# Engine rebalancing: norm accumulation, gated-linear-attention level masks and memory softmax scaling move between engines, and the mixed-output reload is issued earlier

A Trainium2 kernel in Tile, reviewed for correctness before it was run.

## The reference

~~~python
import jax, jax.numpy as jnp
from jax import lax
import numpy as np
D_MODEL = 1024
BATCH = 1
SEQ = 1024
DEPTH = 2
N_A = DEPTH // 2
N_B = DEPTH - N_A
MEM_LEN = 256
MEM_HEADS = 4
MEM_DH = D_MODEL // (2 * MEM_HEADS)
MEM_WIDTH = MEM_HEADS * MEM_DH
GLA_HEADS = 4
GLA_DV = D_MODEL // (2 * GLA_HEADS)
GLA_DK = GLA_DV // 2
GLA_QK = GLA_HEADS * GLA_DK
GLA_V = GLA_HEADS * GLA_DV
GLA_RANK = 16
GLA_TAU = 16.0
GLA_CHUNK = 64
NSA_HEADS = 8
NSA_GROUPS = 2
NSA_HPG = NSA_HEADS // NSA_GROUPS
NSA_DH = D_MODEL // (2 * NSA_HEADS)
NSA_WIDTH = NSA_HEADS * NSA_DH
KV_WIDTH = NSA_GROUPS * NSA_DH
CMP_BLOCK = 32
CMP_STRIDE = 16
CMP_HIDDEN = 256
SEL_BLOCK = 64
SEL_TOPN = 16
WINDOW = 512
Q_BLOCK = 128
FFN_DIM = ((8 * D_MODEL // 3 + 127) // 128) * 128
CONV_WIDTH = 3
EPS = 1e-6
A_PROJ = 2 * GLA_QK + 2 * GLA_V + GLA_RANK + MEM_WIDTH
B_PROJ = NSA_WIDTH + 3 * NSA_HEADS + MEM_WIDTH
SHARED_KV_PROJ = 6 * KV_WIDTH
kernel_name = 'yoco_gla_nsa_hybrid'
F32 = jnp.float32
def rmsnorm(x, g):
    xf = x.astype(F32)
    y = xf * lax.rsqrt(jnp.mean(xf * xf, axis=-1, keepdims=True) + EPS)
    return y.astype(x.dtype) * g
def split_cols(z, widths):
    idx = [int(i) for i in np.cumsum(widths)[:-1]]
    return jnp.split(z, idx, axis=-1)
def masked_softmax(s, mask):
    s = jnp.where(mask, s.astype(F32), -jnp.inf)
    m = jnp.max(s, axis=-1, keepdims=True)
    m = jnp.where(jnp.isfinite(m), m, 0.0)
    e = jnp.exp(s - m)
    return e / jnp.maximum(jnp.sum(e, axis=-1, keepdims=True), 1e-30)
def alibi_slopes(n):
    return jnp.exp2(-8.0 * jnp.arange(1, n + 1, dtype=F32) / n)
def mem_attend(mq, mem_k, mem_v):
    B, T, _ = mq.shape
    qh = mq.reshape(B, T, MEM_HEADS, MEM_DH) * (MEM_DH ** -0.5)
    s = jnp.einsum('bthd,bmhd->bhtm', qh, mem_k)
    p = jax.nn.softmax(s.astype(F32), axis=-1).astype(mem_v.dtype)
    return jnp.einsum('bhtm,bmhd->bthd', p, mem_v).reshape(B, T, MEM_WIDTH)
def gla_chunked(q, k, v, log_a):
    B, T, H, DK = q.shape
    DV = v.shape[-1]
    C = GLA_CHUNK
    NC = T // C
    def chunks(a):
        return a.astype(F32).reshape(B, NC, C, H, a.shape[-1]).transpose(1, 0, 3, 2, 4)
    causal = jnp.tril(jnp.ones((C, C), dtype=bool))[:, :, None]
    def step(S, inp):
        qc, kc, vc, gc = inp
        b = jnp.cumsum(gc, axis=2)
        b_last = b[:, :, -1:, :]
        o_inter = jnp.einsum('bhtd,bhde->bhte', qc * jnp.exp(b), S)
        decay = jnp.exp(jnp.where(causal, b[:, :, :, None, :] - b[:, :, None, :, :], -jnp.inf))
        attn = jnp.einsum('bhtd,bhsd,bhtsd->bhts', qc, kc, decay)
        o = o_inter + jnp.einsum('bhts,bhse->bhte', attn, vc)
        S = jnp.exp(b_last[:, :, 0, :])[..., None] * S + jnp.einsum('bhsd,bhse->bhde', kc * jnp.exp(b_last - b), vc)
        return S, o
    S0 = jnp.zeros((B, H, DK, DV), F32)
    _, o = lax.scan(step, S0, (chunks(q), chunks(k), chunks(v), chunks(log_a)))
    return o.transpose(1, 0, 3, 2, 4).reshape(B, T, H, DV)
def gla_layer_mix(h, mem_k, mem_v, w_in, w_alpha, b_alpha, g_head, w_out):
    B, T, _ = h.shape
    q, k, v, r, alr, mq = split_cols(h @ w_in, [GLA_QK, GLA_QK, GLA_V, GLA_V, GLA_RANK, MEM_WIDTH])
    q = q.reshape(B, T, GLA_HEADS, GLA_DK) * (GLA_DK ** -0.5)
    k = k.reshape(B, T, GLA_HEADS, GLA_DK)
    v = v.reshape(B, T, GLA_HEADS, GLA_DV)
    log_a = jax.nn.log_sigmoid((alr @ w_alpha + b_alpha).astype(F32)) / GLA_TAU
    log_a = log_a.reshape(B, T, GLA_HEADS, GLA_DK)
    o = gla_chunked(q, k, v, log_a).astype(h.dtype)
    o = rmsnorm(o, g_head).reshape(B, T, GLA_V) * jax.nn.silu(r)
    m = mem_attend(mq, mem_k, mem_v)
    return jnp.concatenate([o, m], axis=-1) @ w_out
def compress_blocks(a, pe, w1, w2):
    B, T, G, DH = a.shape
    n_sub = CMP_BLOCK // CMP_STRIDE
    sub = a.reshape(B, T // CMP_STRIDE, CMP_STRIDE, G, DH)
    ncmp = T // CMP_STRIDE - n_sub + 1
    blocks = jnp.concatenate([sub[:, i:i + ncmp] for i in range(n_sub)], axis=2)
    blocks = blocks + pe[:, None, :]
    flat = blocks.transpose(0, 1, 3, 2, 4).reshape(B, ncmp, G, CMP_BLOCK * DH)
    return jax.nn.gelu(flat @ w1) @ w2
def nsa_shared_kv(x, g_kv, w_kv, pe_k, pe_v, w_ck1, w_ck2, w_cv1, w_cv2):
    B, T, _ = x.shape
    kv = (rmsnorm(x, g_kv) @ w_kv).reshape(B, T, 6, NSA_GROUPS, NSA_DH)
    k_c, v_c, k_s, v_s, k_w, v_w = [kv[:, :, i] for i in range(6)]
    return (compress_blocks(k_c, pe_k, w_ck1, w_ck2), compress_blocks(v_c, pe_v, w_cv1, w_cv2),
            k_s, v_s, k_w, v_w)
def selection_overlap(ncmp, ns):
    cs = jnp.arange(ncmp) * CMP_STRIDE
    ss = jnp.arange(ns) * SEL_BLOCK
    ov = jnp.minimum(cs[:, None] + CMP_BLOCK, ss[None, :] + SEL_BLOCK) - jnp.maximum(cs[:, None], ss[None, :])
    return jnp.clip(ov, 0, None).astype(F32) / CMP_BLOCK
def nsa_attend(q, gates, k_cmp, v_cmp, k_slc, v_slc, k_win, v_win):
    B, T, H, DH = q.shape
    G, HPG = NSA_GROUPS, NSA_HPG
    nqb = T // Q_BLOCK
    ncmp = k_cmp.shape[1]
    ns = T // SEL_BLOCK
    n_sel = min(SEL_TOPN, ns)
    slope = alibi_slopes(H).reshape(G, HPG)[None, None, :, :, None]
    cmp_end = jnp.arange(ncmp) * CMP_STRIDE + CMP_BLOCK - 1
    overlap = selection_overlap(ncmp, ns)
    def to_blocks(a):
        return a.reshape(B, ns, SEL_BLOCK, G, DH).transpose(0, 3, 1, 2, 4)
    ks_b, vs_b = to_blocks(k_slc), to_blocks(v_slc)
    pad = ((0, 0), (WINDOW, 0), (0, 0), (0, 0))
    kw_pad, vw_pad = jnp.pad(k_win, pad), jnp.pad(v_win, pad)
    gather = jax.vmap(jax.vmap(lambda blocks, ix: blocks[ix]))
    sel_off = jnp.arange(SEL_BLOCK)
    win_off = jnp.arange(Q_BLOCK + WINDOW)
    blk = jnp.arange(ns)
    def one_block(inp):
        qi, gi, bi = inp
        t = bi * Q_BLOCK + jnp.arange(Q_BLOCK)
        dist_c = (t[:, None] - cmp_end[None, :])
        s = jnp.einsum('bqghd,bngd->bqghn', qi, k_cmp).astype(F32) - slope * dist_c.astype(F32)[None, :, None, None, :]
        p_c = masked_softmax(s, (dist_c >= 0)[None, :, None, None, :])
        o_c = jnp.einsum('bqghn,bngd->bqghd', p_c.astype(v_cmp.dtype), v_cmp)
        cur = t // SEL_BLOCK
        imp = jnp.einsum('bqghn,nj->bqgj', p_c, overlap)
        valid = (blk[None, :] <= cur[:, None])[None, :, None, :]
        forced = ((blk[None, :] == 0) | (blk[None, :] == cur[:, None]) | (blk[None, :] == cur[:, None] - 1))[None, :, None, :]
        imp = jnp.where(forced, jnp.inf, jnp.where(valid, imp, -jnp.inf))
        _, idx = lax.top_k(imp, n_sel)
        idx = idx.transpose(0, 2, 1, 3)
        kg = gather(ks_b, idx).reshape(B, G, Q_BLOCK, n_sel * SEL_BLOCK, DH)
        vg = gather(vs_b, idx).reshape(B, G, Q_BLOCK, n_sel * SEL_BLOCK, DH)
        pos = (idx[..., None] * SEL_BLOCK + sel_off).reshape(B, G, Q_BLOCK, n_sel * SEL_BLOCK)
        dist_s = (t[None, None, :, None] - pos).transpose(0, 2, 1, 3)[:, :, :, None, :]
        s = jnp.einsum('bqghd,bgqsd->bqghs', qi, kg).astype(F32) - slope * dist_s.astype(F32)
        p_s = masked_softmax(s, dist_s >= 0)
        o_s = jnp.einsum('bqghs,bgqsd->bqghd', p_s.astype(vg.dtype), vg)
        start = bi * Q_BLOCK
        kw = lax.dynamic_slice_in_dim(kw_pad, start, Q_BLOCK + WINDOW, axis=1)
        vw = lax.dynamic_slice_in_dim(vw_pad, start, Q_BLOCK + WINDOW, axis=1)
        kpos = start - WINDOW + win_off
        dist_w = t[:, None] - kpos[None, :]
        mask_w = ((dist_w >= 0) & (dist_w < WINDOW) & (kpos >= 0)[None, :])[None, :, None, None, :]
        s = jnp.einsum('bqghd,bkgd->bqghk', qi, kw).astype(F32) - slope * dist_w.astype(F32)[None, :, None, None, :]
        p_w = masked_softmax(s, mask_w)
        o_w = jnp.einsum('bqghk,bkgd->bqghd', p_w.astype(vw.dtype), vw)
        return gi[..., 0:1] * o_c + gi[..., 1:2] * o_s + gi[..., 2:3] * o_w
    qb = q.reshape(B, nqb, Q_BLOCK, G, HPG, DH).transpose(1, 0, 2, 3, 4, 5)
    gb = gates.reshape(B, nqb, Q_BLOCK, G, HPG, 3).transpose(1, 0, 2, 3, 4, 5).astype(q.dtype)
    out = lax.map(one_block, (qb, gb, jnp.arange(nqb)))
    return out.transpose(1, 0, 2, 3, 4, 5).reshape(B, T, H * DH)
def nsa_layer_mix(h, shared, mem_k, mem_v, w_in, w_out):
    B, T, _ = h.shape
    q, gl, mq = split_cols(h @ w_in, [NSA_WIDTH, 3 * NSA_HEADS, MEM_WIDTH])
    q = q.reshape(B, T, NSA_HEADS, NSA_DH) * (NSA_DH ** -0.5)
    gates = jax.nn.sigmoid(gl.reshape(B, T, NSA_HEADS, 3))
    o = nsa_attend(q, gates, *shared)
    m = mem_attend(mq, mem_k, mem_v)
    return jnp.concatenate([o, m], axis=-1) @ w_out
def conv_ffn(h, w_up, conv_w, conv_b, w_down):
    T = h.shape[1]
    a, b = jnp.split(h @ w_up, 2, axis=-1)
    a_pad = jnp.pad(a, ((0, 0), (CONV_WIDTH - 1, 0), (0, 0)))
    a = sum(a_pad[:, j:j + T] * conv_w[j] for j in range(CONV_WIDTH)) + conv_b
    return (jax.nn.silu(a) * b) @ w_down
def setup_inputs(seed: int = 0) -> dict:
    key = jax.random.key(seed)
    ks = jax.random.split(key, 26)
    def nrm(k, shape, scale):
        return jax.random.normal(k, shape, F32) * scale
    def gain(k, shape):
        return 1.0 + 0.02 * jax.random.normal(k, shape, F32)
    D = D_MODEL
    return {
        'x': nrm(ks[0], (BATCH, SEQ, D), 1.0),
        'mem': nrm(ks[1], (BATCH, MEM_LEN, D), 1.0),
        'g_mix': gain(ks[2], (DEPTH, D)),
        'g_ffn': gain(ks[3], (DEPTH, D)),
        'g_mem': gain(ks[4], (DEPTH, D)),
        'w_mem_kv': nrm(ks[5], (DEPTH, D, 2 * MEM_WIDTH), D ** -0.5),
        'w_up': nrm(ks[6], (DEPTH, D, 2 * FFN_DIM), D ** -0.5),
        'conv_w': nrm(ks[7], (DEPTH, CONV_WIDTH, FFN_DIM), CONV_WIDTH ** -0.5),
        'conv_b': nrm(ks[8], (DEPTH, FFN_DIM), 0.01),
        'w_down': nrm(ks[9], (DEPTH, FFN_DIM, D), FFN_DIM ** -0.5),
        'a_w_in': nrm(ks[10], (N_A, D, A_PROJ), D ** -0.5),
        'a_w_alpha': nrm(ks[11], (N_A, GLA_RANK, GLA_QK), GLA_RANK ** -0.5),
        'a_b_alpha': nrm(ks[12], (N_A, GLA_QK), 0.01),
        'a_g_head': gain(ks[13], (N_A, GLA_DV)),
        'a_w_out': nrm(ks[14], (N_A, GLA_V + MEM_WIDTH, D), (GLA_V + MEM_WIDTH) ** -0.5),
        'g_kv': gain(ks[15], (D,)),
        'w_kv': nrm(ks[16], (D, SHARED_KV_PROJ), D ** -0.5),
        'pe_k': nrm(ks[17], (CMP_BLOCK, NSA_DH), 0.1),
        'pe_v': nrm(ks[18], (CMP_BLOCK, NSA_DH), 0.1),
        'w_ck1': nrm(ks[19], (CMP_BLOCK * NSA_DH, CMP_HIDDEN), (CMP_BLOCK * NSA_DH) ** -0.5),
        'w_ck2': nrm(ks[20], (CMP_HIDDEN, NSA_DH), CMP_HIDDEN ** -0.5),
        'w_cv1': nrm(ks[21], (CMP_BLOCK * NSA_DH, CMP_HIDDEN), (CMP_BLOCK * NSA_DH) ** -0.5),
        'w_cv2': nrm(ks[22], (CMP_HIDDEN, NSA_DH), CMP_HIDDEN ** -0.5),
        'b_w_in': nrm(ks[23], (N_B, D, B_PROJ), D ** -0.5),
        'b_w_out': nrm(ks[24], (N_B, NSA_WIDTH + MEM_WIDTH, D), (NSA_WIDTH + MEM_WIDTH) ** -0.5),
        'g_final': gain(ks[25], (D,)),
    }
def reference(x, mem, g_mix, g_ffn, g_mem, w_mem_kv, w_up, conv_w, conv_b, w_down,
              a_w_in, a_w_alpha, a_b_alpha, a_g_head, a_w_out,
              g_kv, w_kv, pe_k, pe_v, w_ck1, w_ck2, w_cv1, w_cv2,
              b_w_in, b_w_out, g_final):
    B, M, _ = mem.shape
    shared = None
    for l in range(DEPTH):
        if l == N_A:
            shared = nsa_shared_kv(x, g_kv, w_kv, pe_k, pe_v, w_ck1, w_ck2, w_cv1, w_cv2)
        mkv = (rmsnorm(mem, g_mem[l]) @ w_mem_kv[l]).reshape(B, M, 2, MEM_HEADS, MEM_DH)
        mem_k, mem_v = mkv[:, :, 0], mkv[:, :, 1]
        h = rmsnorm(x, g_mix[l])
        if l < N_A:
            x = x + gla_layer_mix(h, mem_k, mem_v, a_w_in[l], a_w_alpha[l], a_b_alpha[l], a_g_head[l], a_w_out[l])
        else:
            j = l - N_A
            x = x + nsa_layer_mix(h, shared, mem_k, mem_v, b_w_in[j], b_w_out[j])
        x = x + conv_ffn(rmsnorm(x, g_ffn[l]), w_up[l], conv_w[l], conv_b[l], w_down[l])
    return rmsnorm(x, g_final)
_drawn_inputs = setup_inputs
def setup_inputs(seed=0):
    import zlib
    import numpy as np
    out = dict(_drawn_inputs(seed))
    spreads = {}
    factors = {'g_mix': 2.741,
     'g_ffn': 2.956,
     'g_mem': 8.0,
     'conv_b': 8.0,
     'a_b_alpha': 8.0,
     'a_g_head': 5.801,
     'g_kv': 8.0,
     'pe_k': 8.0,
     'pe_v': 23.076,
     'g_final': 7.853}
    for name, (base, spread) in spreads.items():
        noise = np.random.default_rng([zlib.crc32(name.encode()), seed]).standard_normal(out[name].shape)
        drawn = base * np.exp(spread * noise) if base else spread * noise
        out[name] = __import__('jax').numpy.asarray(drawn.astype(out[name].dtype))
    for name, factor in factors.items():
        out[name] = (out[name] * factor).astype(out[name].dtype)
    return out
~~~

## The kernel before

This version passed the check below.

Parts that the change does not touch are left out, as marked.

~~~python
from contextlib import ExitStack
import concourse.bass as bass
import concourse.tile as tile
from concourse import mybir
from concourse._compat import with_exitstack
F32 = mybir.dt.float32
F32R = mybir.dt.float32r
U8 = mybir.dt.uint8
AF = mybir.ActivationFunctionType
ALU = mybir.AluOpType
AX = mybir.AxisListType
P = 128
D = 1024
KT = 8
T = 1024
HT = 512
NF = 22
EPS = 1e-6
NEG = -1e30
LEVELS = (64, 32, 16, 8, 4, 2, 1)
C_MIX, C_FFN, C_MEM, C_KV, C_FIN, C_HEAD = 0, 16, 32, 48, 56, 64
C_CW = 65
C_CB = C_CW + 2 * NF * 3
C_ALL = C_CB + 2 * NF
K_ID, K_U, K_S, K_W, K_C = 0, 128, 256, 1280, 1920
K_ALL = 2104
# ... lines 27 to 53 left out
):
    nc = tc.nc
    cp = ctx.enter_context(tc.tile_pool(name="cp", bufs=1))
    wp = ctx.enter_context(tc.tile_pool(name="wp", bufs=1))
    sp = ctx.enter_context(tc.tile_pool(name="sp", bufs=4))
    pp = ctx.enter_context(tc.tile_pool(name="pp", bufs=8, space=bass.MemoryType.PSUM))
    dp = ctx.enter_context(tc.tile_pool(name="dp", bufs=1, space=bass.MemoryType.DRAM))
# ... lines 61 to 64 left out
    def U(dt=F32, s="u"):
        return wp.tile([P, HT], dt, tag="u", name=nm(s), bufs=14)
    def V(dt=F32, s="v"):
        return wp.tile([P, 2 * HT], dt, tag="v", name=nm(s), bufs=32)
    def PS(s="ps"):
        return pp.tile([P, HT], F32, tag="ps", name=nm(s))
    def S(shape, dt=F32, s="s", bufs=4):
        return sp.tile(list(shape), dt, tag=s, name=nm(s), bufs=bufs)
# ... lines 73 to 99 left out
    cs = cp.tile([P, C_ALL], F32, name="cs")
    nc.scalar.dma_start(cs, cst)
    idu = cp.tile([P, 2 * P], F32, name="idu")
    ident = idu[:, K_ID : K_ID + P]
    umat = idu[:, K_U : K_U + P]
    on_d = cp.tile([P, P], F32, name="on_d")
    nc.vector.memset(on_d, 1.0 / D)
    on_h = cp.tile([P, P], F32, name="on_h")
    nc.vector.memset(on_h, 1.0 / P)
    epsc = cp.tile([P, 1], F32, name="epsc")
    nc.vector.memset(epsc, EPS)
    onec = cp.tile([P, 1], F32, name="onec")
    nc.vector.memset(onec, 1.0)
    LN_EXP = "natural_log_exp_and_others"
    nc.scalar.preload_act_table_set(LN_EXP)
    def follow(n, after, reason):
        tc.add_manual_dep(
# ... lines 117 to 125 left out
    def wrl(s, n=1024):
        return wp.tile([P, n], F32R, tag="wrl", name=nm(s), bufs=6)
    def wraw(src, n=1024, s="w", gain=None):
        raw = wp.tile([P, n], F32, tag="raw", name=nm(s), bufs=4)
# ... lines 130 to 133 left out
    last_raw = [None]
    def scaled(raw, c, k, eng=None):
        rv = raw.rearrange("p (k c) -> p k c", k=k)
        g = cs[:, c : c + k].unsqueeze(2).broadcast_to(list(rv.shape))
        (eng or nc.vector).tensor_tensor(rv, rv, g, ALU.mult)
    def wload(src, n=1024, s="w", gain=None):
        return wsplit(wraw(src, n, s, gain), n, s)
    def wsplit(raw, n=1024, s="w"):
        wr, wl = wrl(s + "r", n), wrl(s + "l", n)
        nc.scalar.activation(wr, raw, AF.Copy)
        nc.vector.tensor_tensor(wl, raw, f(wr), ALU.subtract)
        return wr, wl
    def kc(t):
        return t.rearrange("p (k c) -> p k c", k=KT)
    def wtile(src, s="w", gain=None, eng=None):
        wr, wl = wload(src, n=src.shape[-1], s=s, gain=None if gain is None else (gain, KT, eng))
        return tuple(t.rearrange("p (k c) -> p k c", c=P) for t in (wr, wl))
    def projg(ps, w, h):
# ... lines 152 to 162 left out
    def packed(src, n, s, gain=None, after=None):
        raw = S([P, 256], s="praw", bufs=1)[:, : KT * n]
        d = nc.gpsimd.dma_start(raw, src)
        if after is not None:
            follow(d, after, "order")
        if gain is not None:
            scaled(raw, gain, KT)
        w = wrl(s)
        nc.gpsimd.memset(f(w), 0.0)
        rv = raw.rearrange("p (k c) -> p k c", k=KT)
        wv = kc(w)
        nc.scalar.activation(wv[:, :, 0:n], rv, AF.Copy)
        nc.vector.tensor_tensor(wv[:, :, 32 : 32 + n], rv, f(w).rearrange("p (k c) -> p k c", k=KT)[:, :, 0:n], ALU.subtract)
        return wv
    def packed_proj(ps, w, h):
        for k in range(KT):
            hr, hl = h[k]
            mm(ps, w[:, k, :], hr, start=(k == 0), stop=False)
            mm(ps, w[:, k, :], hl, start=False, stop=(k == KT - 1))
    def rl_into(r, l, src, scale=None):
        if scale is None:
            nc.scalar.activation(r, src, AF.Copy)
            nc.vector.tensor_tensor(l, src, f(r), ALU.subtract)
        else:
            nc.scalar.activation(r, src, AF.Copy, scale=scale)
            nc.vector.scalar_tensor_tensor(l, src, scale, f(r), ALU.mult, ALU.subtract)
    def rl(src, scale=None, s="rl"):
        t = V(F32R, s)
        r, l = t[:, :HT], t[:, HT:]
        rl_into(r, l, src, scale)
        return r, l
    def inv_rms(ms, n, y=None, a=None):
        y = U(s="rs") if y is None else y
        a = U(s="rt") if a is None else a
        nc.scalar.activation(a[:, :n], ms, AF.Ln, bias=epsc)
        nc.scalar.activation(y[:, :n], a[:, :n], AF.Exp, scale=-0.5)
        nc.vector.scalar_tensor_tensor(a[:, :n], ms, EPS, y[:, :n], ALU.add, ALU.mult)
        nc.vector.tensor_tensor(a[:, :n], a[:, :n], y[:, :n], ALU.mult)
        nc.vector.tensor_scalar(a[:, :n], a[:, :n], -0.5, 1.5, ALU.mult, ALU.add)
        nc.vector.tensor_tensor(y[:, :n], y[:, :n], a[:, :n], ALU.mult)
        return y
    class Norm:
        def __init__(self, width=HT, pool=True):
            self.eng = (nc.gpsimd if pool else nc.vector, nc.vector)
            self.acc = [None, None]
            self.n = 0
            self.w = width
        def square(self, xt, s):
            t = U(s=s)[:, : self.w]
            nc.scalar.activation(t, xt, AF.Square)
            return t
        def add(self, xt):
            j = self.n % 2
            self.n += 1
            if self.acc[j] is None:
                self.acc[j] = self.square(xt, "nacc")
            else:
                sq = self.square(xt, "nsq")
                self.eng[j].tensor_tensor(self.acc[j], self.acc[j], sq, ALU.add)
        def add_last(self, xt):
            self.acc.append(self.square(xt, "nsq"))
        def done(self):
            ms = PS("ms")[:, : self.w]
            if len(self.acc) == 2:
                nc.vector.tensor_tensor(self.acc[1], self.acc[1], self.acc[0], ALU.add)
                self.acc = self.acc[1:]
            n = len(self.acc)
            for j in range(n):
                mm(ms, on_d, self.acc[j], start=(j == 0), stop=(j == n - 1))
            return inv_rms(ms, self.w)
        def by_token(self):
            n = self.w // P
            pt = PS("mst")
            for c in range(n):
                for j, a in enumerate(self.acc):
                    mm(
                        pt[:, c : c + 1],
                        a[:, c * P : (c + 1) * P],
                        on_d[:, 0:1],
                        start=(j == 0),
                        stop=(j == len(self.acc) - 1),
                    )
            return inv_rms(pt[:, :n], n, S([P, 4], s="rst", bufs=3), S([P, 4], s="rtt", bufs=2))
    def gained(get, rs, gc, h, odd=(1, 3, 5, 7)):
        for k in range(KT):
            hf = U(s="hf")
            eng = nc.gpsimd if k in odd else nc.vector
            eng.tensor_tensor(hf, get(k), rs, ALU.mult)
            h.append(rl(hf, None if gc is None else col(gc + k), s="h"))
            yield 1.0
    def normed(norm, get, gc, h):
        yield from gained(get, norm.done(), gc, h)
    def reload(src, half, eng=None):
        def get(k):
            t = U(s="xre")
            (eng or nc.sync).dma_start(t, src[k, :, hs(half)])
            return t
        return get
    class MemKV:
        def __init__(self, l):
            self.l = l
        def load(self, eng):
            M = 256
# ... lines 266 to 271 left out
            for j in range(4):
                eng.dma_start(self.xm[j], mem[:, 2 * j : 2 * j + 2, :])
            self.h = []
            for j in range(4):
# ... lines 276 to 281 left out
        def square(self, eng):
            M = 256
            acc = self.acc = U(s="macc")
            for j in range(4):
                nc.scalar.activation(self.xm[j], self.xm[j], AF.Square)
                for i in range(2):
                    sq = self.xm[j][:, i * M : (i + 1) * M]
                    if j == 0 and i == 0:
                        eng.tensor_tensor(acc[:, :M], sq, self.xm[j][:, M:], ALU.add)
                    elif j > 0:
                        eng.tensor_tensor(acc[:, :M], acc[:, :M], sq, ALU.add)
        def norm(self):
            M = 256
            acc = self.acc
            ms = PS("mms")
            mm(ms[:, :M], on_d, acc[:, :M], start=True, stop=True)
            for m in range(2):
                mm(ms[:, M + m : M + m + 1], acc[:, m * P : (m + 1) * P], on_d[:, 0:1], start=True, stop=True)
            self.rs = inv_rms(ms[:, : M + 2], M + 2)
        def project(self):
            M = 256
# ... lines 303 to 336 left out
            for m in range(2):
                self.V.append(rl(pv[m], scale=self.rs[:, M + m : M + m + 1], s="mV"))
    om_d = dp.tile([KT, P, T], F32, name="om_d")
    x_r = dp.tile([KT, P, T], F32, name="x_r")
    gb_d = dp.tile([NF // 2, 7, P, HT], F32, name="gb_d")
    PRE = 6
    h_d = dp.tile([4, P, HT], F32, name="h_d")
    pre_d = dp.tile([2 * PRE, P, HT], F32, name="pre_d")
    BLK = ("B11", "T1", "B21", "B22", "T2", "T3", "T4")
    DOWN = ((4, "T4"), (1, "B11"), (6, "T2"), (2, "B21"), (7, "T3"), (5, "T1"), (3, "B22"))
    class MemHead:
        def __init__(self, mkv, hd, half):
            self.mkv, self.hd, self.half = mkv, hd, half
        def query(self, w, h, rs):
            pq = PS("mq")
# ... lines 352 to 355 left out
        def scores(self):
            M = 256
            hd = self.hd
            qr, ql = self.q
            kr, kl = (t[:, (hd % 2) * M : (hd % 2 + 1) * M] for t in self.mkv.K[hd // 2])
            mn = S([P, 4], s="mmn", bufs=3)
            sm = S([P, 4], s="msm", bufs=3)
            pt = V(s="mp")
            for j in range(2):
                ps = PS("msc")
                for i in range(2):
                    t = 2 * j + i
                    o = ps[:, i * M : (i + 1) * M]
                    a, b = qr[:, t * P : (t + 1) * P], ql[:, t * P : (t + 1) * P]
                    mm(o, a, kr, start=True, stop=False)
                    mm(o, a, kl, start=False, stop=False)
                    mm(o, b, kr, start=False, stop=True)
                nc.vector.tensor_reduce(
                    mn[:, 2 * j : 2 * j + 2], ps.rearrange("p (t m) -> p t m", t=2), axis=AX.X, op=ALU.min
                )
                for i in range(2):
                    t = 2 * j + i
                    nc.scalar.activation(
                        pt[:, t * M : (t + 1) * M],
                        ps[:, i * M : (i + 1) * M],
                        AF.Exp,
                        bias=mn[:, t : t + 1],
                        scale=-1.0,
                        accum_out=sm[:, t : t + 1],
                    )
            rc = S([P, 4], s="mrc", bufs=3)
            nc.vector.reciprocal(rc, sm)
            for t in range(4):
                sl = slice(t * M, (t + 1) * M)
                nc.vector.tensor_scalar(pt[:, sl], pt[:, sl], rc[:, t : t + 1], None, ALU.mult)
            self.pt = pt
        def turn(self):
            M = 256
            pxs = []
            for m in range(2):
                px = PS("mpt")
                for t in range(4):
                    c = t * M + m * P
                    nc.tensor.transpose(px[:, t * P : (t + 1) * P], self.pt[:, c : c + P], ident)
                pxs.append(rl(px, s="mpT"))
            self.pxs = pxs
        def value(self):
            hd, half = self.hd, self.half
            po = PS("mo")
            for m in range(2):
                pr, pl = self.pxs[m]
                vr, vl = (a[:, hd * P : (hd + 1) * P] for a in self.mkv.V[m])
                mm(po, vr, pr, start=(m == 0), stop=False)
                mm(po, vl, pr, start=False, stop=False)
                mm(po, vr, pl, start=False, stop=(m == 1))
            o = U(s="mof")
            nc.scalar.activation(o, po, AF.Copy)
            nc.gpsimd.dma_start(om_d[4 + hd, :, hs(half)], o)
    class Attend:
        def __init__(self, n):
            self.heads = []
            order = [("scores", 0), ("scores", 1)]
# ... lines 418 to 426 left out
        def rest(self):
            while self.order:
                self.step()
                yield 1.2
    def mem_query(mkv, jobs, att, rs, gain=None):
        for hd, wsrc, hh in jobs:
            w = wtile(wsrc, "wmq", gain)
            for half, h in hh:
                m = MemHead(mkv, hd, half)
                yield from m.query(w, h, rs[half])
                att.heads.append(m)
    def beside(dense, att, first, every):
        for n, y in enumerate(dense):
            yield y
            if n >= first and (n - first) % every == 0 and att.order:
                att.step()
                yield 1.2
    xs = [None] * KT
    def om_prep(half, om):
        get = reload(om_d, half)
        for k in range(KT):
# ... lines 448 to 461 left out
    def second_half(op, wsrc, xsrc, nn, gc):
        om = []
        def prep():
            yield 6.0
            yield from om_prep(1, om)
        weave((op, 5.2 * KT), (prep(), 10.0 + 6.0))
        B = {}
        weave(
            (out_proj(wsrc, 1, xsrc, nn[1], om), 41.0),
            (blocks0(nn[0], gc, B), 20.0),
        )
        return B, blocks1(nn[1], gc, B)
    def scaled_x(half, rs, gc, ks_):
        for k in ks_:
# ... lines 476 to 501 left out
        for j in range(4):
            B[7].append(rl(lo[j][:, b], s="B"))
        yield "67"
        for j in range(4):
            tt(lo[j][:, b], hi[j][:, b], lo[j][:, a], ALU.subtract)
            tt(hi[j][:, a], hi[j][:, a], lo[j][:, a], ALU.subtract)
            B[5].append(rl(lo[j][:, b], s="B"))
        yield "5"
        for j in range(4):
            B[4].append(rl(hi[j][:, a], s="B"))
        yield "4"
        for j in range(4):
            t = U(s="hre")
            nc.sync.dma_start(t, h_d[j])
            B[3].append(rl(t, s="B"))
        yield "3"
    wal = cp.tile([65, 256], F32, name="wal")
    umask = cp.tile([P, len(LEVELS), 64], U8, name="umask")
    ind = cp.tile([P, 2], F32, name="ind")
    nc.vector.memset(ind, 0.0)
    for p in range(2):
        nc.vector.memset(ind[p * 64 : p * 64 + 64, p : p + 1], 1.0)
    def mix_a():
        mkv = MemKV(0)
        state = [None]
        last_x = [None]
        def stats(half, h=None):
            n = Norm(pool=False)
            tvs = []
            for k2 in range(4):
                t = V(s="x0")
                tv = t.rearrange("p (k t) -> p k t", k=2)
                if half == 0:
                    for i in range(2):
                        last_x[0] = nc.sync.dma_start(tv[:, i, :], x[2 * k2 + i, :, hs(half)])
                        if k2 + i == 0:
                            w0.append(wraw(a_w[2], s="wqk"))
                else:
                    nc.gpsimd.dma_start(tv, x[2 * k2 : 2 * k2 + 2, :, hs(half)].rearrange("k p t -> p k t"))
                tvs.append(tv)
            for k2, tv in enumerate(tvs):
                for i in range(2):
                    if h is not None:
                        h.append(rl(tv[:, i, :], col(C_MIX + 2 * k2 + i), s="h"))
                        if k2 + i == 0:
                            w0[0] = wsplit(w0[0], s="wqk")
                        yield 1.0
            for k2, tv in enumerate(tvs):
                for i in range(2):
                    n.add(tv[:, i, :])
                    yield 0.5
            yield 2.0
            rs[half] = n.done()
            rst[half] = n.by_token()
            yield 1.0
        def second_x(h):
            get = reload(x, 1, nc.gpsimd)
            for k in range(KT):
                h.append(rl(get(k), col(C_MIX + k), s="h"))
                yield 1.0
        def qkv_a(half, h, after=None):
# ... lines 563 to 582 left out
            nc.vector.tensor_tensor(aT[0:64, :], pa[0:64, :], rs[half][0:64, :], ALU.mult)
            nc.gpsimd.memset(aT[64:65, :], 1.0)
            yield 3.5
            pv = [PS("gv") for _ in range(4)]
# ... lines 587 to 599 left out
            for c2 in range(2):
                v = V(s="vt")
                for i in range(2):
                    c = 2 * c2 + i
                    nc.scalar.activation(v[:, hs(i)], pv[c], AF.Copy, scale=rst[half][:, c : c + 1])
                    vt.append(v[:, hs(i)])
            self_out.append((kt, qt, vt, aT))
# ... lines 607 to 620 left out
        def gla(half, kt, qt, vt, aT, sr):
            A = [V(s="A") for _ in range(2)]
# ... lines 623 to 626 left out
            for j in range(2):
# ... lines 628 to 632 left out
                nc.scalar.activation(ej, pz, AF.Abs)
                nc.scalar.activation(ej, ej, AF.Exp, scale=-1.0)
                nc.scalar.activation(ej, ej, AF.Ln, bias=onec)
                nc.vector.scalar_tensor_tensor(la[:, hs(j)], pz, 0.0, ej, ALU.min, ALU.subtract)
# ... lines 637 to 640 left out
            dd = S([P, 16], s="dd", bufs=2)
            nc.scalar.activation(dd, pd[:, 0:16], AF.Copy)
            yield 0.9
            b = V(s="b")
            for j in range(2):
                pb = PS("b")
                for i in range(4):
                    o = j * HT + i * P
                    mm(pb[:, i * P : (i + 1) * P], la[:, o : o + P], umat, start=True, stop=True)
                nc.scalar.activation(b[:, hs(j)], pb, AF.Copy)
                yield 0.9
            def lev(L):
                d = V(s="dec")
                bv = b.rearrange("p (k u l) -> p k u l", u=2, l=L)
                dv = d.rearrange("p (k u l) -> p k u l", u=2, l=L)
                n = 2 * HT // (2 * L)
                end = bv[:, :, 0, L - 1 : L].broadcast_to([P, n, L])
                nc.vector.tensor_tensor(dv[:, :, 0, :], end, bv[:, :, 0, :], ALU.subtract)
                nc.vector.tensor_tensor(dv[:, :, 1, :], bv[:, :, 1, :], end, ALU.subtract)
                nc.scalar.activation(d, d, AF.Exp)
                z = V(s="z")
                nc.gpsimd.memset(z, 0.0)
                tv = kt.rearrange("p (k u l) -> p k u l", u=2, l=L)
                nc.vector.tensor_tensor(dv[:, :, 0, :], dv[:, :, 0, :], tv[:, :, 0, :], ALU.mult)
                for p in range(2):
                    pr = slice(p * 64, p * 64 + 64)
                    zv = z[pr].rearrange("p (o q k l) -> p o q k l", q=2, k=64 // L, l=L)[:, :, p]
                    d5 = d[pr].rearrange("p (o k u l) -> p o k u l", o=8, u=2, l=L)[:, :, :, 1, :]
                    q5 = qt[pr].rearrange("p (o k u l) -> p o k u l", o=8, u=2, l=L)[:, :, :, 1, :]
                    (nc.vector, nc.gpsimd)[p].tensor_tensor(zv, d5, q5, ALU.mult)
                return d, z.rearrange("p (o q) -> p o q", o=8)
            ready = [lev(LEVELS[0]), lev(LEVELS[1])]
            yield 0.9
            for j in range(2):
                nc.vector.tensor_tensor(
                    blocks(A[j], P),
                    ident.unsqueeze(1).broadcast_to([P, 8, P]),
                    dd[:, 8 * j : 8 * j + 8].unsqueeze(2).broadcast_to([P, 8, P]),
                    ALU.mult,
                )
            for n, L in enumerate(LEVELS):
                if n + 2 < len(LEVELS):
                    ready.append(lev(LEVELS[n + 2]))
                d, z = ready[n]
                pl = [PS("lev") for _ in range(2)]
                for j in range(2):
                    for i in range(4):
                        o = 4 * j + i
                        mm(
                            pl[j][:, i * P : (i + 1) * P],
                            d[:, o * P : (o + 1) * P],
                            z[:, o, :],
                            start=True,
                            stop=True,
                        )
                    nc.vector.copy_predicated(
                        A[j].rearrange("p (h k u l) -> p h k u l", h=8, u=2, l=L)[:, :, :, 1, :],
# ... lines 698 to 712 left out
            for j in range(2):
                pk = PS("kdT")
                for i in range(4):
                    o = j * HT + i * P
                    nc.tensor.transpose(pk[:, i * P : (i + 1) * P], kd[:, o : o + P], ident)
                nc.scalar.activation(kT[:, hs(j)], pk, AF.Copy)
                yield 0.5
            for j in range(2):
# ... lines 721 to 777 left out
                for p in range(2):
                    sq = U(s="gsq")
                    nc.scalar.activation(sq, po[p], AF.Square)
                    ms = PS("gms")
                    mm(ms, on_h, sq, start=True, stop=True)
                    yield 0.9
                    a = U(s="grs")
                    nc.scalar.activation(a, ms, AF.Ln, bias=epsc)
                    nc.scalar.activation(a, a, AF.Exp, scale=-0.5)
                    nc.scalar.activation(sq, a, AF.Square)
                    nc.vector.scalar_tensor_tensor(sq, ms, EPS, sq, ALU.add, ALU.mult)
                    nc.vector.tensor_scalar(sq, sq, -0.5, 1.5, ALU.mult, ALU.add)
                    nc.vector.scalar_tensor_tensor(a, po[p], col(C_HEAD), a, ALU.mult, ALU.mult)
                    nc.vector.tensor_tensor(a, a, sq, ALU.mult)
                    for hp in range(2):
                        hd = 2 * hp + p
# ... lines 794 to 796 left out
                        t0 = half * HT + j * 256
                        nc.gpsimd.dma_start(
                            om_d[hd, :, t0 : t0 + 256].rearrange("p (c t) -> p c t", c=2), av
                        )
        nn = [Norm(), Norm()]
        self_out = []
        h = [[], []]
# ... lines 804 to 806 left out
        drain(take(st, 16))
        follow(nc.gpsimd.dma_start(idu, kst[:, : 2 * P]), last_x[0], "order")
        follow(nc.gpsimd.dma_start(wal, w_alpha), last_x[0], "order")
        mf = U(s="mskf")
        follow(nc.gpsimd.dma_start(mf[:, :448], msk), last_x[0], "order")
        nc.gpsimd.tensor_copy(umask, mf[:, :448].rearrange("p (l u) -> p l u", u=64))
        qa = qkv_a(0, h[0], last_x[0])
        drain(take(qa, 8))
        drain(st)
        mkv.load(nc.sync)
        weave((qa, 38.0), (stats(1), 12.0))
        om0 = []
        op0 = out_proj(a_wo, 0, x, nn[0], om0)
        for half in range(2):
            sr = []
            def fill():
                jobs = [(hd, a_w[8 + hd], [(half, h[half])]) for hd in range(4)]
                if half == 0:
                    yield from mkv.project()
                yield from gate_gen(half, h[half], sr)
                att = Attend(4)
                if half == 0:
                    both = blend(
                        (mem_query(mkv, jobs, att, rs), 21.0), (later(15.0, second_x(h[1])), 15.0 + 10.0)
                    )
                    yield from beside(both, att, 4, 3)
                    yield from beside(qkv_a(1, h[1]), att, 0, 3)
                else:
                    yield from beside(mem_query(mkv, jobs, att, rs), att, 4, 3)
                    yield from beside(om_prep(0, om0), att, 3, 5)
                    yield from beside(take(op0, 16), att, 0, 3)
                yield from att.rest()
            weave((gla(half, *self_out[half], sr), (40.0, 36.0)[half]), (fill(), (132.0, 84.0)[half]))
        return second_half(op0, a_wo, x, nn, C_FFN)
    x_d = dp.tile([KT, P, T], F32, name="x_d")
    def ffn(l, blocks_, after):
        B, rest = blocks_
        segs = [(0, HT), (HT, HT)]
        ends = segs if l == 0 else [(0, HT), (HT, HT // 2), (HT + HT // 2, HT // 2)]
        nn = [Norm(w, False) for _, w in ends]
        silu = [None]
        ring = {}
        def slot(what, n, make):
            if what not in ring:
                ring[what] = [make() for _ in range(n)]
                turn[what] = 0
            turn[what] += 1
            return ring[what][turn[what] % n]
        turn = {}
        def either(n):
            if "A" not in ring:
                ring["A"] = [(V(F32R, "Ah"), V(F32R, "Al")) for _ in range(2)]
            return ring["A"][n]
        def raws():
            return [wp.tile([P, 1024], F32, tag="raw", name=nm("wu"), bufs=4) for _ in range(2)]
        class Up:
            def __init__(self, i, early):
                self.i, self.early = i, early
                self.A = {}
                self.s1 = None
            def load(self):
                self.raw = slot("raw", 2, raws)
                for k, t in enumerate(self.raw):
                    nc.sync.dma_start(t[:, :HT], w_up[l, self.i, :, hs(k)])
                    nc.sync.dma_start(t[:, HT:], w_up[l, NF + self.i, :, hs(k)])
            def split(self, keys, src, hi, lo, past=None):
                a = nc.scalar.activation(hi, src, AF.Copy)
                b = nc.vector.tensor_tensor(lo, src, f(hi), ALU.subtract)
                if past is not None:
# ... lines 876 to 887 left out
            def sums(self):
                (a0, b0), (a1, b1) = ((t[:, hs(0)], t[:, hs(1)]) for t in self.raw)
                tt = nc.gpsimd.tensor_tensor
                tt(b1, b0, b1, ALU.add)
                tt(b0, a0, b0, ALU.subtract)
# ... lines 893 to 906 left out
            def pre(self):
# ... lines 908 to 913 left out
                t = U(s="a0")
                nc.scalar.activation(t, self.X, AF.Copy)
                nc.scalar.dma_start(pre_d[2 * self.i + 1], t)
            def again(self):
# ... lines 918 to 920 left out
            def p1(self):
                self.X = PS("fx")
                self.product(self.X, 1, True, True)
                self.s1 = U(s="s1")
                self.kept = nc.scalar.activation(self.s1, self.X, AF.Copy)
            def p2(self):
                self.product(self.X, 2, False, True)
# ... lines 928 to 949 left out
            def taps(self, src, edge):
                cw = C_CW + (l * NF + self.i) * 3
                c = U(s="fc")
                nc.scalar.activation(c, src, AF.Identity, bias=col(C_CB + l * NF + self.i), scale=col(cw + 2))
                for tap, sh in ((1, 1), (0, 2)):
                    nc.vector.scalar_tensor_tensor(
# ... lines 956 to 962 left out
            def taps0(self):
                self.edge = S([P, 2], s="edge", bufs=3)
                nc.scalar.activation(self.edge, self.X[:, HT - 2 :], AF.Copy)
                self.c = [self.taps(self.X, None)]
            def act0(self):
# ... lines 968 to 1065 left out
        NP = NF // 2
# ... lines 1067 to 1071 left out
        AHEAD, READY = 6, 3
# ... lines 1073 to 1092 left out
        def operand(i):
# ... lines 1094 to 1118 left out
            if len(b_ring) < 3:
                b_ring.append(wp.tile([P, 1024], F32R, tag="raw", name=nm("db"), bufs=4))
# ... lines 1121 to 1124 left out
            for t, ring_, k in ((src, a_ring, 4), (raw_ring[i % AHEAD], b_ring, 3)):
                w = ring_[i % k]
                nc.scalar.activation(w[:, hs(0)], t, AF.Copy)
                b = tt(w[:, hs(1)], t, f(w)[:, hs(0)], ALU.subtract)
                made = made or b
# ... lines 1130 to 1147 left out
        def done(k, half):
            if l == 0:
                nc.scalar.dma_start(x_d[k, :, hs(half)], xs[k][:, hs(half)])
            for norm, (t0, w) in zip(nn, ends):
                if t0 // HT == half:
                    xv = xs[k][:, t0 : t0 + w]
# ... lines 1154 to 1161 left out
        def evac(r, m, ps):
# ... lines 1163 to 1165 left out
            elif r == 1:
                s1[m] = U(s="ds")
                nc.scalar.activation(s1[m], ps, AF.Copy)
            elif r == 6:
                tt(s1[m], ps, s1[m], ALU.add)
# ... lines 1171 to 1194 left out
        TAIL = 3
        def down():
# ... lines 1197 to 1228 left out
            end_ = len(steps) - 1
            segs_ = [(t0 - HT, w) for t0, w in ends if t0 >= HT]
            bank = ps["B"]
            for t0, w in segs_:
                c = slice(t0, t0 + w)
                for m in range(4):
# ... lines 1235 to 1237 left out
                    tt(xv, bank[m][:, c], xv, ALU.add)
                    norm = nn[[e[0] for e in ends].index(HT + t0)]
                    if l == 0:
                        nc.scalar.dma_start(x_d[m, :, hs(1)], xv)
# ... lines 1242 to 1248 left out
        drain(take(d, 5 * NP + 1))
        return after(d, nn, ends)
    def after_ffn0(d, nn, segs=None):
        rs, rst = [None] * 2, [None] * 2
        def take_x(half, ks_):
# ... lines 1254 to 1256 left out
        def norm(half):
            rs[half] = nn[half].done()
            rst[half] = nn[half].by_token()
            yield 0.5
        hh = [[None] * KT, [None] * KT]
# ... lines 1262 to 1272 left out
    def mix_b(second, h, rs, rst):
        G_KV, G_B = C_KV, C_MIX + 8
# ... lines 1275 to 1279 left out
        pe_t = S([P, 2, 16], s="pe", bufs=1)
        nc.gpsimd.dma_start(pe_t, pe)
        ckt = [[V(s="ck") for _ in range(2)] for _ in range(2)]
        for pair in ckt:
            for t in pair:
                nc.gpsimd.memset(t, 0.0)
        def comp_in(kind, half, ps):
            t = U(s="kcs")
            nc.vector.tensor_tensor(t, ps, rs[half], ALU.mult)
            pv = t.rearrange("p (m j) -> p j m", j=16)
            for jh in range(2):
# ... lines 1291 to 1293 left out
                for g in range(2):
                    gr = slice(g * 64, g * 64 + 64)
                    nc.scalar.activation(ck[0:64, :, g, 32 * half : 32 * half + 32], pv[gr, js, :], AF.Copy)
                    nc.scalar.activation(
                        ck[64:128, :, g, 32 * half - 1 + m0 : 32 * half + 31], pv[gr, js, m0:], AF.Copy
                    )
                if half == 1:
                    cv = ckt[kind][jh].rearrange("p (j n) -> p j n", j=8)
                    pb = pe_t[:, kind, js].unsqueeze(2).broadcast_to([P, 8, P])
                    nc.vector.tensor_tensor(cv, cv, pb, ALU.add)
        wkc = [wtile(kv_w[kind], "wkc", G_KV, nc.gpsimd) for kind in range(2)]
        wg = packed(b_wg, 24, "wg", G_B)
        gsb = []
# ... lines 1307 to 1317 left out
        weave((front(0), 14.0), (second, 9.0))
        mkv = MemKV(1)
        mkv.load(nc.sync)
        drain(front(1))
        mkv.square(nc.vector)
        c2 = S([P, 256], s="praw", bufs=1).rearrange("p (k c) -> p k c", k=2)
        nc.gpsimd.dma_start(c2, w_c2)
        fold = cp.tile([64, 24], F32, name="fold")
        nc.vector.tensor_tensor(fold, ident[0:64, 0:24], ident[0:64, 32:56], ALU.add)
        ope = cp.tile([P, 8, 24], F32, name="ope")
# ... lines 1328 to 1332 left out
        nc.vector.tensor_scalar(opf, pg[:, :192], -87.0, None, ALU.max)
        nc.scalar.activation(opf, opf, AF.Exp, scale=-1.0)
        nc.vector.tensor_scalar(opf, opf, 1.0, None, ALU.add)
        hid = [S([P, 2, P], s="state", bufs=2) for i in range(2)]
# ... lines 1337 to 1401 left out
        kss = wp.tile([P, 1024], F32, tag="wrl", name=nm("kss"), bufs=6)
        ksw = wp.tile([P, 1024], F32, tag="raw", name=nm("ksw"), bufs=4)
# ... lines 1404 to 1455 left out
        class Unit:
            def __init__(self, u, qt):
                self.u, self.qt = u, qt
            def first(self):
# ... lines 1460 to 1467 left out
                for i in range(2):
# ... lines 1469 to 1475 left out
                    self.sc.append((ss, sw))
                    def bias(ps, ap, out, init, acc):
                        nc.vector.tensor_tensor_reduce(out, ps, ap, -slope, init, ALU.add, ALU.min, acc)
                    for br, (t, n) in enumerate(((ss, qt + 1), (sw, nw))):
# ... lines 1480 to 1526 left out
            def second(self):
# ... lines 1528 to 1565 left out
                LAG, RUN = 3, 2
# ... lines 1567 to 1616 left out
    def finish(seg, nrm):
# ... lines 1618 to 1620 left out
        for k in range(KT):
# ... lines 1622 to 1635 left out
            yield 1.0
    def after_ffn1(d, nn, segs):
        drain(take(d, 5))
        weave((finish(segs[0], nn[0]), 9.0), (take(d, 10), 27.0))
# ... lines 1640 to 1718 left out
def kernel(**inputs):
# ... lines 1720 to 1727 left out
    for name, a in laid.items():
        arrays[f"in_{name}_dram"] = a
        args.append(nc.dram_tensor(f"in_{name}_dram", a.shape, _mybir.dt.from_np(a.dtype), kind="ExternalInput").ap())
    args.append(nc.dram_tensor("out_0_dram", (KT, P, T), _mybir.dt.float32, kind="ExternalOutput").ap())
# ... lines 1732 to 1737 left out
~~~

## The change

The change takes elementwise work off GpSimd and evens out the load on VectorE and ScalarE. All `Norm` accumulation and both halves of the masked query product in `lev` now run on VectorE. The layer-0 memory softmax is normalised on ScalarE with a per-partition scale. The reload and hi/lo split of the first half's mixed output, `om_prep(0, om0)`, is issued before the second half's memory queries, so that `op0` finds its operands ready.

~~~diff
--- before.py
+++ after.py
@@ -201,10 +201,9 @@
         nc.vector.tensor_scalar(a[:, :n], a[:, :n], -0.5, 1.5, ALU.mult, ALU.add)
         nc.vector.tensor_tensor(y[:, :n], y[:, :n], a[:, :n], ALU.mult)
         return y
     class Norm:
-        def __init__(self, width=HT, pool=True):
-            self.eng = (nc.gpsimd if pool else nc.vector, nc.vector)
+        def __init__(self, width=HT):
             self.acc = [None, None]
             self.n = 0
             self.w = width
         def square(self, xt, s):
@@ -217,9 +216,9 @@
             if self.acc[j] is None:
                 self.acc[j] = self.square(xt, "nacc")
             else:
                 sq = self.square(xt, "nsq")
-                self.eng[j].tensor_tensor(self.acc[j], self.acc[j], sq, ALU.add)
+                nc.vector.tensor_tensor(self.acc[j], self.acc[j], sq, ALU.add)
         def add_last(self, xt):
             self.acc.append(self.square(xt, "nsq"))
         def done(self):
             ms = PS("ms")[:, : self.w]
@@ -386,9 +385,12 @@
             rc = S([P, 4], s="mrc", bufs=3)
             nc.vector.reciprocal(rc, sm)
             for t in range(4):
                 sl = slice(t * M, (t + 1) * M)
-                nc.vector.tensor_scalar(pt[:, sl], pt[:, sl], rc[:, t : t + 1], None, ALU.mult)
+                if self.mkv.l == 0:
+                    nc.scalar.activation(pt[:, sl], pt[:, sl], AF.Copy, scale=rc[:, t : t + 1])
+                else:
+                    nc.vector.tensor_scalar(pt[:, sl], pt[:, sl], rc[:, t : t + 1], None, ALU.mult)
             self.pt = pt
         def turn(self):
             M = 256
             pxs = []
@@ -525,9 +527,9 @@
         mkv = MemKV(0)
         state = [None]
         last_x = [None]
         def stats(half, h=None):
-            n = Norm(pool=False)
+            n = Norm()
             tvs = []
             for k2 in range(4):
                 t = V(s="x0")
                 tv = t.rearrange("p (k t) -> p k t", k=2)
@@ -666,9 +668,9 @@
                     pr = slice(p * 64, p * 64 + 64)
                     zv = z[pr].rearrange("p (o q k l) -> p o q k l", q=2, k=64 // L, l=L)[:, :, p]
                     d5 = d[pr].rearrange("p (o k u l) -> p o k u l", o=8, u=2, l=L)[:, :, :, 1, :]
                     q5 = qt[pr].rearrange("p (o k u l) -> p o k u l", o=8, u=2, l=L)[:, :, :, 1, :]
-                    (nc.vector, nc.gpsimd)[p].tensor_tensor(zv, d5, q5, ALU.mult)
+                    nc.vector.tensor_tensor(zv, d5, q5, ALU.mult)
                 return d, z.rearrange("p (o q) -> p o q", o=8)
             ready = [lev(LEVELS[0]), lev(LEVELS[1])]
             yield 0.9
             for j in range(2):
@@ -831,10 +833,10 @@
                     )
                     yield from beside(both, att, 4, 3)
                     yield from beside(qkv_a(1, h[1]), att, 0, 3)
                 else:
+                    yield from om_prep(0, om0)
                     yield from beside(mem_query(mkv, jobs, att, rs), att, 4, 3)
-                    yield from beside(om_prep(0, om0), att, 3, 5)
                     yield from beside(take(op0, 16), att, 0, 3)
                 yield from att.rest()
             weave((gla(half, *self_out[half], sr), (40.0, 36.0)[half]), (fill(), (132.0, 84.0)[half]))
         return second_half(op0, a_wo, x, nn, C_FFN)
@@ -842,9 +844,9 @@
     def ffn(l, blocks_, after):
         B, rest = blocks_
         segs = [(0, HT), (HT, HT)]
         ends = segs if l == 0 else [(0, HT), (HT, HT // 2), (HT + HT // 2, HT // 2)]
-        nn = [Norm(w, False) for _, w in ends]
+        nn = [Norm(w) for _, w in ends]
         silu = [None]
         ring = {}
         def slot(what, n, make):
             if what not in ring:
~~~

## The check

The check is the build for the chip, then a run in the instruction-level simulator with its race detector on. The run must end, and the outputs must be finite and agree with the reference within bounds. The ways it can end:

A. it passes
B. a data race: two accesses to the same memory (SBUF, PSUM or DRAM) that nothing orders, a PSUM bank conflict among them
C. a semaphore race: a wait that different increments can meet, or an increment or clear that is not ordered with a wait and can change what the wait sees
D. deadlock or hang: instructions wait on each other for ever, whether the build finds the cycle, the simulator stops, or the run times out
E. NaN or inf turns up in an output or on the way
F. wrong values: finite, but they differ from the reference by more than the check allows
G. a read of memory that was never written or still holds another tile's data, or an access out of bounds
H. the build refuses the kernel: no space, an operand or instruction that the hardware rules do not allow, or a check of the builder such as low-precision accumulation
I. the chip stops the program with an error

## The review, before the run

**V slots, tag "v", 32 buffers (least trusted).** `om_prep(0, om0)` now fills `om0` before `mem_query`. Its eight `rl` tiles, assuming one per k in the body not shown, are live together with the eight `h[1]` tiles. Before, `h[1]` had its last reader first.

Count for half 1 inside the level loop:
- `h[1]` 8, `om0` 8, `mkv.K` 2 and `mkv.V` 2 make 20.
- `kt`, `qt`, two `vt`, `b` and two `A` make 7, so 27 are held for long.
- `ready` looks two levels ahead, so `d` and `z` add up to 6, giving 33 in code order.
- Attention adds about 5 more: `q`, `pt` and two `mpT` per head in flight.

In code order this exceeds 32, so the question is whether the excess is a cycle. Slots are taken at first write, and other ready work may pass a blocked write.
- The five spare slots cover the two that one level needs. The matmuls of level n read `d` and `z` already written and need only PSUM, so they free two slots without any later "v" tile.
- `q` is freed by the score matmuls into `msc`, which do not need `pt`.
- `pt` is freed by the transposes into `mpt`, which do not need the `mpT` tiles.
- `mpT` is freed by `value`, which needs one PSUM tile.
- The `h[1]` tiles go once the fourth query's matmuls have run.

Eight PSUM banks cover these steps. The `gate_gen` results `sr` are not shown. Two more "v" tiles would leave three slots, still enough; four more would leave one and block `d` against `z`. At [P, HT] per head, `U` tiles or two packed `V` tiles are likelier. Half 0 already overlaps `h[0]` and `h[1]` through `second_x`, with `mkv` and `gla` live, and that passed.

**DRAM `om_d`.** The early reload reads half 0 of all eight rows. Rows 0–3 are written by `gla(0)` and rows 4–7 by `MemHead.value`. The half-0 `weave` is written out completely, including `att.rest()`, before half 1's `fill` begins, so every write precedes the read in code order and Tile orders the pair. Half-1 writes use other columns.

**`om0` against `op0`.** `yield from om_prep(0, om0)` finishes before `take(op0, 16)`, so the list is complete.

**Attention steps.** The old `beside(om_prep(0, om0), att, 3, 5)` also stepped `att`. Those steps now fall into `beside(take(op0, 16), att, 0, 3)` or `att.rest()`, so no head is lost.

**U slots.** `reload` tiles stream through the 14 buffers, each freed by its split. In code order the `reload` tiles are held no longer than before.

**ScalarE normalisation.** `activation(pt[:, sl], pt[:, sl], AF.Copy, scale=rc[:, t : t + 1])` works in place on fp32 SBUF with a [P, 1] scale. The form is already used for `v` in `qkv_a`. The Trainium skill's "ScalarE: Activation LUTs" page says cheap functions such as copy sit in every table set, so no extra table switch arises. `self.mkv.l` is set in `MemKV.__init__`, and Tile orders `reciprocal` before the read.

**`lev` product.** For p = 1, `d5`, `q5` and `zv` all start at partition 64. The two SBUF inputs therefore share a quadrant, and the hang in the skill's "VectorE: DVE Perf Modes" page cannot arise. The GpSimd `memset(z, 0.0)` still precedes both writes.

**`Norm`.** The visible callers `Norm()` and `Norm(w)` match the new signature. `self.eng` has no visible reader left. Accumulators and their order are unchanged; only the engine differs.

**Numerics.** Every moved operation stays fp32 with the same formula. The top-k in layer 1 takes 16 of 16 blocks, so small differences cannot flip a selection.

**PSUM.** No new tile, accumulation group or engine outside its access rights. GpSimd touched only SBUF here.

Chances: A 0.70, B 0.03, C 0.01, D 0.18, E 0.01, F 0.03, G 0.01, H 0.02, I 0.01.

Forecast: A

## The result

The version deadlocked.

~~~text
DeadlockException: Deadlock detected!
Tile praw_1055_8552 (needed by I-8553, InstDMACopy from kernel.py::1326) is waiting for a slot of tag 'praw' of pool 'sp' (bufs=1); all of that tag's slots are held by praw_1019_8275.
Tile z_419_2288 (needed by I-2289, InstMemset from kernel.py::664) is waiting for a slot of tag 'v' of pool 'wp' (bufs=32); all of that tag's slots are held by A_348_1950, A_349_1951, b_367_2028, dec_404_2235, dec_418_2284, gk_279_1520, gq_280_1521, h_230_1308, h_232_1319, h_238_1340, h_243_1360, h_256_1409, h_258_1414, h_270_1479, h_276_1506, mK_124_734, mK_126_739, mV_150_863, mV_151_866, om_391_2191, om_397_2212, om_399_2217, om_401_2227, om_403_2232, om_409_2253, om_411_2258, om_413_2268, sr_354_1963, sr_355_1964, vt_346_1944, vt_347_1947, z_405_2239.
Tile wor_498_2713 (needed by I-2715, InstActivation from kernel.py::143) is waiting for a slot of tag 'wrl' of pool 'wp' (bufs=6); all of that tag's slots are held by wmql_442_2420, wmql_463_2520, wmqr_441_2419, wmqr_462_2519, wol_475_2588, wor_474_2587.
Tile wo_552_3014 (needed by I-3015, InstDMACopy from kernel.py::130) is waiting for a slot of tag 'raw' of pool 'wp' (bufs=4); all of that tag's slots are held by wo_497_2711, wo_508_2777, wo_518_2829, wo_546_2976.
If the tiles on a line above must be live at the same time, raise bufs= for their tag or give some of them another tag.
  line 1734, in kernel: with _tile.TileContext(nc) as tc:
~~~

## The repair

A later version passed the same check. Against the failing version:

~~~diff
--- before.py
+++ after.py
@@ -828,20 +828,20 @@
                 yield from gate_gen(half, h[half], sr)
                 att = Attend(4)
                 if half == 0:
                     both = blend(
                         (mem_query(mkv, jobs, att, rs), 21.0), (later(15.0, second_x(h[1])), 15.0 + 10.0)
                     )
                     yield from beside(both, att, 4, 3)
                     yield from beside(qkv_a(1, h[1]), att, 0, 3)
                 else:
-                    yield from om_prep(0, om0)
                     yield from beside(mem_query(mkv, jobs, att, rs), att, 4, 3)
+                    yield from beside(om_prep(0, om0), att, 3, 5)
                     yield from beside(take(op0, 16), att, 0, 3)
                 yield from att.rest()
             weave((gla(half, *self_out[half], sr), (40.0, 36.0)[half]), (fill(), (132.0, 84.0)[half]))
         return second_half(op0, a_wo, x, nn, C_FFN)
     x_d = dp.tile([KT, P, T], F32, name="x_d")
     def ffn(l, blocks_, after):
         B, rest = blocks_
         segs = [(0, HT), (HT, HT)]
         ends = segs if l == 0 else [(0, HT), (HT, HT // 2), (HT + HT // 2, HT // 2)]
~~~

## Why

**What fills the tag.** The fault is the placement of `yield from om_prep(0, om0)` before `mem_query`. The tool lists 32 holders of tag 'v':

- eight `h` tiles and eight `om` tiles: 16
- `mK` 2 and `mV` 2: 20
- `gk`, `gq`, `b`, two `A`, two `vt`: 27
- two `sr`: 29
- `dec_404`, `z_405`, `dec_418`: 32

The waiter is `z_419_2288`, needed by the memset at line 664, `nc.gpsimd.memset(z, 0.0)`.

**Code order.** The last number in a tile's name follows code order: `z_419_2288` is needed by I-2289. The last `om` tile, 2268, and `dec_418`, 2284, come before the waiter.

The readers that would free the long-held tiles come after it:

- The `h` tiles last until the memory queries are done, and two query weight pairs still held are numbered 2419 and later.
- The `om` tiles are read by `op0`, whose earliest weights on the list are numbered 2587.
- `mK` and `mV` wait for attention.
- `gk`, `gq`, `b`, `A`, `vt` and `sr` wait for the rest of `gla`.

Only the level tiles turn over quickly, and 29 long-held tiles leave them three slots. `lev` writes `d`, then `z`, and the loop calls `lev(LEVELS[n + 2])` before level n's matmuls. In strict code order two finished pairs and a new `d` are live when the new `z` is needed. That makes 29 + 5 held and one more wanted.

**How it closes.** `z_419` needs one of the 32 holders released. As far as the names show, `dec_404` and `z_405` come from the `lev` call just before `dec_418`. The pair of the call before that is read by matmuls that stand after `z_419` in the code, yet it is not on the list, so those matmuls did run ahead. The nearest release left was `dec_404` and `z_405`, through the next level's matmuls, and those had not all run. One way this can happen follows from the slot rule, by which tiles of one tag are first written in code order. Every later 'v' tile queues behind `z_419`, including `pt` and `mpT`, and the `q` tiles if they come from `rl`. Score matmuls then cannot run. Their `msc` tiles share tag "ps" with the `lev` outputs, so a `lev` tile behind an unwritten `msc` tile waits too.

The waits on 'wrl', 'raw' and 'praw' are for tiles numbered 2713, 3014 and 8552. They lie further down the code and look like consequences.

**The repair.** It moves `om_prep` back after `mem_query`, inside `beside(om_prep(0, om0), att, 3, 5)`. The `om` tiles then follow the queries in the 'v' order, so `h` can go before or while `om` arrives. Taking the eight `om` tiles off the list leaves 21 long-held tiles at this point and eleven slots for the levels and attention. `bufs` is unchanged and nothing is muted, so this cures the conflict.

The repair leaves the rest of the change in place and passes. The `Norm` accumulation and the `lev` product on VectorE and the ScalarE scaling in `MemHead.scores` are therefore not the cause on their own. The restored `beside` also steps `att` between the reloads; no run separates that from the move.

**Not settled.** No tag "ps" line is printed, so the exact link that kept `dec_404` and `z_405` alive is inferred. Which levels the three tiles belong to is not counted here. `gate_gen`, most of `om_prep` and most of `query` are not shown. How much margin the repaired version has is unknown.

## On a chip

No harm would reach a chip: the exception comes from the `with _tile.TileContext(nc) as tc:` line while the kernel is being built, so no program exists to run. This rests on the tool message; the shortage of slots is real for the code as written, not a false alarm of the checker.

## The review in hindsight

The review chose the right tag and nearly the right sum. It listed 27 long-held tiles and allowed for `sr`: "Two more "v" tiles would leave three slots, still enough". The tool shows exactly that case, 29 plus three, and three was not enough.

The step that fell short is "The matmuls of level n read `d` and `z` already written and need only PSUM, so they free two slots without any later "v" tile." For level n it came true, since that level's pair is not among the holders. With three slots the next level's matmuls had to run ahead as well, and for them the review took a free bank as sufficient. It did not check which "ps" tiles come earlier in code order, or what those need. `PS("msc")` and `PS("lev")` share one tag, and the `msc` matmuls read `self.q`. The review freed `q`, `pt` and `mpT` one after another, although `pt` and `mpT`, and `q` if it comes from `rl`, queue in one tag behind the stuck `z`.

The visible code already warned of this: `ready.append(lev(LEVELS[n + 2]))` stands before level n's matmuls, so a margin of three cannot hold one pair and the next. The review itself noted that code order exceeds 32, then let reordering carry the verdict.

The appeal to half 0 was weak too, since no `om` tiles are live there. `sr` lies in parts left out, so its count could not be known.

## What to carry to other kernels

When a change writes a group of tiles earlier, add that group to everything still held at the tightest loop of the work woven beside it, and count in code order, with look-ahead. If the sum exceeds `bufs`, do not trust reordering until each freeing instruction is checked against the first-write order of every tag it needs, PSUM included. Work that shares a tag with a stalled write cannot be assumed to go on.
